# A change to a kernel

A Trainium2 kernel in raw Bass. Each change is traced through the code before it is run; then its result is given, and at the end why.

## The inputs

From the reference program:

~~~python
D_MODEL = 1024
BATCH = 1
SEQ = 256
DEPTH = 1
DEC_BATCH = 1
DEC_SEQ = 2048
PAST_LEN = 128
ATT_HEADS = 8
KV_HEADS = 2
HEAD_DIM = 64
GQA_GROUP = ATT_HEADS // KV_HEADS
ATT_W = ATT_HEADS * HEAD_DIM
WINDOW = 128
BLOCK = 128
N_BUCKETS = 32
MAX_DIST = 128
HY_CH = D_MODEL - ATT_W
SHORT_K = 3
FILTER_HIDDEN = 64
N_BANDS = 16
POS_DIM = 1 + 2 * N_BANDS
FAST_DECAY_PCT = 0.3
SLOW_DECAY_PCT = 1.5
DECAY_TARGET = 1e-2
IN_W = 3 * HY_CH + (ATT_HEADS + 2 * KV_HEADS) * HEAD_DIM
D_FF = -(-8 * D_MODEL // (3 * 256)) * 256
EPS = 1e-6
kernel_name = "hymba_style_hyena_window_gqa_encoder"
_drawn_inputs = setup_inputs
def setup_inputs(seed: int = 0) -> dict:
    key = jax.random.key(seed)
    ks = jax.random.split(key, 24)
    nrm = lambda k, shape, s: jax.random.normal(k, shape, jnp.float32) * s
    return {
        "x_prompt": nrm(ks[0], (BATCH, SEQ, D_MODEL), 1.0),
        "x_sample": nrm(ks[1], (DEC_BATCH, DEC_SEQ, D_MODEL), 1.0),
        "norm1": 1.0 + nrm(ks[2], (DEPTH, D_MODEL), 0.02),
        "w_in": nrm(ks[3], (DEPTH, D_MODEL, IN_W), D_MODEL ** -0.5),
        "conv_w": nrm(ks[4], (DEPTH, SHORT_K, 3 * HY_CH), SHORT_K ** -0.5),
        "conv_b": nrm(ks[5], (DEPTH, 3 * HY_CH), 0.02),
        "f_w1": nrm(ks[6], (DEPTH, POS_DIM, FILTER_HIDDEN), POS_DIM ** -0.5),
        "f_b1": nrm(ks[7], (DEPTH, FILTER_HIDDEN), 0.02),
        "f_freq": 1.0 + nrm(ks[8], (DEPTH, FILTER_HIDDEN), 0.02),
        "f_w2": nrm(ks[9], (DEPTH, FILTER_HIDDEN, FILTER_HIDDEN), FILTER_HIDDEN ** -0.5),
        "f_b2": nrm(ks[10], (DEPTH, FILTER_HIDDEN), 0.02),
        "f_w3": nrm(ks[11], (DEPTH, FILTER_HIDDEN, 2 * HY_CH), FILTER_HIDDEN ** -0.5),
        "hy_skip": nrm(ks[12], (DEPTH, HY_CH), 1.0),
        "q_gain": 1.0 + nrm(ks[13], (DEPTH, HEAD_DIM), 0.02),
        "k_gain": 1.0 + nrm(ks[14], (DEPTH, HEAD_DIM), 0.02),
        "sink": nrm(ks[15], (DEPTH, ATT_HEADS), 0.5),
        "rel_bias": nrm(ks[16], (N_BUCKETS, ATT_HEADS), 0.5),
        "hy_gain": 1.0 + nrm(ks[17], (DEPTH, HY_CH), 0.02),
        "at_gain": 1.0 + nrm(ks[18], (DEPTH, ATT_W), 0.02),
        "w_out": nrm(ks[19], (DEPTH, D_MODEL, D_MODEL), D_MODEL ** -0.5),
        "norm2": 1.0 + nrm(ks[20], (DEPTH, D_MODEL), 0.02),
        "w_gate_up": nrm(ks[21], (DEPTH, D_MODEL, 2 * D_FF), D_MODEL ** -0.5),
        "w_down": nrm(ks[22], (DEPTH, D_FF, D_MODEL), D_FF ** -0.5),
    }
def setup_inputs(seed=0):
    import zlib
    import numpy as np
    out = dict(_drawn_inputs(seed))
    spreads = {}
    factors = {'conv_b': 3.008,
     'f_b1': 3.137,
     'f_freq': 5.406,
     'f_b2': 2.736,
     'q_gain': 5.386,
     'k_gain': 5.625,
     'sink': 8.0,
     'hy_gain': 5.013,
     'at_gain': 5.449,
     'norm2': 5.226}
    for name, (base, spread) in spreads.items():
        noise = np.random.default_rng([zlib.crc32(name.encode()), seed]).standard_normal(out[name].shape)
        drawn = base * np.exp(spread * noise) if base else spread * noise
        out[name] = __import__('jax').numpy.asarray(drawn.astype(out[name].dtype))
    for name, factor in factors.items():
        out[name] = (out[name] * factor).astype(out[name].dtype)
    return out
~~~

## The kernel

This version passes the check below. Parts that the changes do not touch are left out, as marked.

~~~python
import math
from contextlib import ExitStack
import concourse.bass as bass
from concourse import mybir
P = 128
D = 1024
KT = D // P
LS, LP = 2048, 256
T = LS + LP
NTT = T // P
CH = 384
NCH = T // CH
HY = 512
CT = HY // P
HEADS, KVH, HD = 8, 2, 64
FF = 2816
FT = FF // P
N1, N2 = 128, 16
NOCT = P // 8
# ... lines 20 to 38 left out
    def sb(self, name, shape, dt=F32):
        return self.ctx.enter_context(self.nc.sbuf_tensor(f"{self.tag}_{name}", shape, dt))
    def ps(self, name, shape):
        return self.ctx.enter_context(self.nc.psum_tensor(f"{self.tag}_{name}", shape, F32))
    def sem(self, name):
        if self.spare:
            return self.spare.pop()
        self.own.append(self.ctx.enter_context(self.nc.semaphore(f"{self.tag}_{name}")))
        return self.own[-1]
# ... lines 48 to 61 left out
def triple(pe, out, still, moving, start, stop, goes_on=False):
    pe.matmul(out, still[0], moving[0], start=start, stop=False, skip_group_check=goes_on)
    pe.matmul(out, still[0], moving[1], start=False, stop=False, skip_group_check=goes_on)
    return pe.matmul(out, still[1], moving[0], start=False, stop=stop, skip_group_check=goes_on)
# ... lines 66 to 81 left out
class Place:
    def __init__(self, nc, tag, base):
        self.nc, self.tag, self.end = nc, tag, base
    def sb(self, name, shape, dt=F32):
        size = 4 * math.prod(shape[1:]) if dt != BF16 else 2 * math.prod(shape[1:])
        held = self.nc.alloc_sbuf_tensor_at(f"{self.tag}_{name}", shape, dt, offset=self.end)
        self.end += (size + 31) // 32 * 32
        return held
def front(nc, ctx, early, x, w_in, norm1, conv, gains, block_ones, ident_in, z, f_w1, f_w2, f_w3, f_cols, skip, decay, fwd, inv, p_fwd, p_inv, dft16,
# ... lines 91 to 94 left out
    HT = T // 2
# ... lines 96 to 158 left out
    def course(now, norm_rows, weights, turn, u_turn, first_half, second_half, evict):
# ... lines 160 to 170 left out
        for r in range(ROUNDS):
            end = units_of(r) - 1
# ... lines 173 to 182 left out
            for i in range(units_of(r)):
# ... lines 184 to 212 left out
                if i == end and r == ROUNDS - 1:
                    yield
                if i < end or r == ROUNDS - 1:
# ... lines 216 to 220 left out
    pr = Place(nc, "pr", SB0)
# ... lines 222 to 228 left out
    gbc_at = pr.end
# ... lines 230 to 236 left out
    cx_at = pr.end
    cx = pr.sb("cx", [P, 2, 2, CH + 2])
    ust_at = pr.end
    ust = pr.sb("ust", [P, 2, 3, P])
    g16 = pr.sb("g16", [P, 3, 2, P], F32R)
    fi = Place(nc, "fi", pr.end)
# ... lines 243 to 262 left out
    fs = Place(nc, "fs", pr.end)
    sa = fs.sb("a", [P, 2, 4, HY])
    sahi = fs.sb("ahi", [P, 2, 4, HY], F32R)
    salo = fs.sb("alo", [P, 2, 4, HY], F32R)
    sout = fs.sb("out", [P, 2, 2, HY])
    ur = Place(nc, "ur", fs.end)
# ... lines 269 to 271 left out
    uhi = ur.sb("uhi", [P, 2, HY], F32R)
    ulo = ur.sb("ulo", [P, 2, HY], F32R)
    ptable = ur.sb("ptable", [P, 2, 2, 2 * LP], F32R)
    qe = Place(nc, "pr", ur.end)
    oc = qe.sb("oc", [P, 2, CH])
# ... lines 277 to 294 stand in the diff
    ir = Place(nc, "ir", pr.end)
    iz = ir.sb("z", [P, 2, 2, HY])
    zhi = ir.sb("zhi", [P, 2, 2, HY], F32R)
    zlo = ir.sb("zlo", [P, 2, 2, HY], F32R)
    itab = ir.sb("table", [P, 2, 2, 2, P], F32R)
    rows_at = ir.end
    rows = ir.sb("rows", [P, 2, HY])
    bias = ir.sb("bias", [P, HEADS, CH])
    bias_end = ir.end
    kept_on = Place(nc, "am", qp.end)
    early_q = kept_on.sb("q", [P, HEADS, P])
    early_k = kept_on.sb("kk", [P, 2, 2, 2, T // 3], F32R)
    br = Place(nc, "br", qe.end - 4 * 2 * 2 * CH - 16928)
# ... lines 308 to 312 left out
    kvst = [Place(nc, "pr", at).sb(name, [P, 2, CH], F32R) for name, at in (("kvst_a", ust_at), ("kvst_b", gbc_at))]
    t_in, t_summed, t_out = r.sems("t_in", 2), r.sem("t_summed"), r.sems("t_out", 2)
    TP, TB = 28, 3
    blocks = Place(nc, "tw", 221408).sb("blocks", [P, TB, 4, P])
# ... lines 317 to 322 left out
    gen = held.ps("gen", [P, 4, 512])
# ... lines 324 to 345 left out
    g_in, a_in, a_high, a_low = f.dma_sem("g_in"), f.sems("a_in", 4), f.sem("a_high"), f.sem("a_low")
    eighths, out_a, out_v, k_stored = f.sem("eighths"), f.sem("out_a"), f.sem("out_v"), f.dma_sems("k_stored", 2)
    y = Room(nc, ctx, "hy")
    us_in, ut_in, ptable_in, pinv_in = y.sems("us_in", 2), y.dma_sems("ut_in", 2), y.dma_sem("ptable_in"), y.dma_sem("pinv_in")
    u_high, u_low, u_spectral, uo_re, uo_im = (y.sem(n) for n in ("u_high", "u_low", "u_spectral", "uo_re", "uo_im"))
    uo_stored, zo_stored, rows_stored = y.dma_sems("uo_stored", 2), y.dma_sems("zo_stored", 2), y.dma_sems("rows_stored", 2)
# ... lines 352 to 357 stand in the diff
    kv_stored = y.dma_sems("kv_stored", 2)
    masked, hot_in, row_sum, row_copied, row_out, fallen_in, flipped, bias_out = (
        y.sem(n) for n in ("masked", "hot_in", "row_sum", "row_copied", "row_out", "fallen_in", "flipped", "bias_out"))
    handed_on, q_first, k_first = y.sem("handed_on"), y.sem("q_first"), y.dma_sem("k_first")
    free_again = f.own + [*us_in, u_high, u_low, u_spectral, uo_re, uo_im, *ha_in, *hk_in, ha_high, ha_low, h_spectral, y_summed, y_high,
# ... lines 363 to 368 left out
        return xs[:, (GT * rd + j) % 5, 512 * h:512 * h + 512].rearrange("p (k c) -> p k c", k=4)
    mlp = gen[0:64, 0:3, 0:CH]
    NJ = NOCT + 2
    def whole(w):
# ... lines 373 to 378 stand in the diff
             first_u, u_step, product_step, return_step, first_z, z_step, eighth_parts, z_parts, opening):
        while now[0] < 2:
            yield
        wave(0, 0)
# ... lines 383 to 418 left out
        for t in range(NOCT):
# ... lines 420 to 432 left out
        for j in range(NJ + 2):
            if j < NJ:
# ... lines 435 to 452 left out
    def sync(sp, opening):
# ... lines 454 to 466 left out
        def bring_w(n):
# ... lines 468 to 474 left out
            for col, size, to in pieces if len(pieces) > 1 else ():
                sp.dma_start(raw[:, n % 2, :, to:to + size], w_in[:, :, col:col + size]).then_inc(raw_in[n % 2], 16)
        def constants():
            for dst, src in ((cw[:], conv), (gq[:], gains), (ones[:], block_ones)):
                sp.dma_start(dst, src).then_inc(consts, 16)
            for dst, src in ((zt[:], z), (w1[:], f_w1), (w2[:], f_w2), (cols[:], f_cols), (w3in[0:64, 0], f_w3[:, 0:HY]),
                             (w3in[0:64, 1], f_w3[:, HY:2 * HY]), (w3in[64:128, 1], f_w3[:, HY:2 * HY])):
                sp.dma_start(dst, src).then_inc(f_consts, 16)
# ... lines 483 to 504 left out
        def store(rd, i, c):
            g = rd - NG
            to = CH * (2 * g + c)
            if is_hyena(rd, i):
                k = x0_tile(i)
                sp.wait_ge(hyena_out, hyena_number(rd, i, c) + 1)
                for a0, a1, o in kept(rd, c):
                    sp.dma_start(x0_dram[k, :, to + a0:to + a1], cx[:, k % 2, c, a0 + o:a1 + o]).then_inc(x0_out[k % 2][c], 16)
            elif i < 6:
                m = query_number(rd, i, c)
                sp.wait_ge(normed, m + 1)
                sp.dma_start(qk_dram[i - 2, :, to:to + CH], oc[:, m % 2, :]).then_inc(q_out[m % 2], 16)
            elif i == 6:
                sp.wait_ge(k_low, 2 * g + c + 1)
                sp.dma_start(k2_dram[:, :, to:to + CH].rearrange("b p c -> p b c"), kvst[c][:].bitcast(F32)).then_inc(kv_stored[c], 16)
# ... lines 520 to 523 left out
        def bring_blocks(m):
# ... lines 525 to 529 left out
            for i in range(2):
                src = w_down[:, 2 * n + i, :].rearrange("p (h c) -> p h c", h=2)[:, :, o:o + P]
                sp.dma_start(blocks[:, m % TB, 2 * i:2 * i + 2], src).then_inc(t_in[m % 2], 16)
# ... lines 533 to 574 left out
        def eighth(t, c):
            if 2 * t + c + 4 < 2 * NOCT:
                bring_a(2 * t + c + 4)
        def bring_u(t):
            if t >= 2:
                sp.wait_ge(u_low, t - 1)
            src = u_samples[t] if t < N2 else u_rows[t * P:(t + 1) * P, :]
            sp.dma_start(us[:, t % 2, :], src).then_inc(us_in[t % 2], 16)
        def first_u():
            for s in range(2):
                sp.wait_ge(u_stored[s], 16 * NU // 2)
            bring_u(0)
            bring_u(1)
# ... lines 588 to 602 stand in the diff
                for s in range(2):
                    sp.wait_ge(k_stored[s], 8 * NOCT)
                bring_k(0)
                bring_k(1)
        def product_step(j):
# ... lines 608 to 610 left out
            elif 2 <= j < NOCT:
                bring_octet(j)
        def return_step(j):
            if -1 <= j < NJ - 3:
                bring_k(j + 3)
        def bring_z(t):
            if t >= 2:
# ... lines 618 to 625 stand in the diff
            if t + 2 < N2:
                bring_z(t + 2)
            if t == 0:
                sp.wait_ge(masked, 1)
                sp.dma_start(brow[0:32, :], rel_bias).then_inc(hot_in, 16)
# ... lines 631 to 659 left out
    def gpsimd(pool, opening):
# ... lines 661 to 672 left out
        def evict(rd, i, c):
            if rd < NG:
                sum_blocks(event(rd, i, c) - 2)
            if rd < NG and i % 2:
                n = CH + 2 if split_chunk(rd, c) else CH
                pool.wait_ge(hyena_out, hyena_number(rd, i, c) + 1)
                pool.tensor_tensor(cx[:, 1, c, 0:n], cx[:, 0, c, 0:n], cx[:, 1, c, 0:n], ALU.mult).then_inc(gated, 1)
        def wave(half, layer):
            if half == 0:
                if layer == 0:
                    pool.wait_ge(f_consts, 16 * 7)
                    pool.wait_ge(x_low, 8)
                    pool.tensor_tensor(w3[0:64, 0, :], w3in[0:64, 0, :], w3in[0:64, 1, :], ALU.add).then_inc(w3_sum, 1)
                    pool.tensor_tensor(w3[0:64, 1, :], w3in[0:64, 0, :], w3in[0:64, 1, :], ALU.subtract).then_inc(w3_sum, 1)
                    pool.tensor_scalar(w3[64:128, 0, :], w3in[64:128, 1, :], -1.0, None, ALU.mult).then_inc(w3_sum, 1)
# ... lines 688 to 691 left out
        def bring_table(t):
            if t < N2:
                pool.dma_start(table[:, t % 2].rearrange("p a b -> p (a b)"), fwd[t]).then_inc(table_in[t % 2], 16)
            else:
                k, n = (t - N2) // 2, t % 2
                for c in range(2):
                    o = c * LP + k * P
                    pool.dma_start(table[:, n, :, c * P:(c + 1) * P], p_fwd[:, n, :, o:o + P]).then_inc(table_in[n], 16)
        def store_part(w):
            pool.wait_ge(copied_a, w + 1)
            pool.wait_ge(copied_v, w + 1)
            if w < 2 * N2:
                dst = f_dram[w // 2, :, w % 2 * 2 * HY:(w % 2 + 1) * 2 * HY]
            else:
                dst = kp_dram[w - 2 * N2]
            pool.dma_start(dst, out[:, w % 2].rearrange("p a c -> p (a c)")).then_inc(stored[w % 2], 16)
# ... lines 708 to 721 left out
        def store_k(t):
            pool.wait_ge(out_a, t + 1)
            pool.wait_ge(out_v, t + 1)
            pool.dma_start(k_dram[t], sout[:, t % 2].rearrange("p a c -> p (a c)")).then_inc(k_stored[t % 2], 16)
        def eighth(t, c):
# ... lines 727 to 730 left out
            if t == 2:
                bring_ut(0)
                bring_ut(1)
                pool.dma_start(ptable[:], p_fwd).then_inc(ptable_in, 16)
        def bring_ut(t):
            pool.dma_start(ut[:, t % 2].rearrange("p a b -> p (a b)"), fwd[t]).then_inc(ut_in[t % 2], 16)
        def first_u():
            store_k(NOCT - 1)
        def store_u(t):
            pool.wait_ge(uo_re, t + 1)
            pool.wait_ge(uo_im, t + 1)
            pool.dma_start(a_dram[t], uo[:, t % 2].rearrange("p q c -> p (q c)")).then_inc(uo_stored[t % 2], 16)
        def u_step(t):
            if t + 2 < N2:
# ... lines 745 to 759 stand in the diff
        def store_z(o):
# ... lines 761 to 768 stand in the diff
            store_z(NJ - 2)
            bring_itab(0)
            bring_itab(1)
        def store_y(t):
# ... lines 773 to 791 left out
        pool.dma_start(g16[:], dft16).then_inc(g_in, 16)
# ... lines 793 to 796 left out
    def tensor(pe, opening):
# ... lines 798 to 807 left out
        def idle_turns(n):
            zeros = out[:, 0, 0, :].bitcast(BF16)
            for _ in range(n):
                pe.matmul(gen[:, 3, 0:CH], zeros[:, 0:P], zeros[:, P:P + CH], start=True, stop=True)
# ... lines 812 to 892 left out
        def wave(half, layer):
# ... lines 894 to 900 left out
            for c in range(3):
                a = slice(HT * half + CH * c, HT * half + CH * c + CH)
                last = pe.matmul(mlp[:, c, :], w2[:] if layer else w1[:], arg[:, a] if layer else zt[:, a], start=True, stop=True)
            last.then_inc(hidden, 1)
        def transform(w):
# ... lines 906 to 909 left out
            for c in range(2):
                if w:
                    pe.wait_ge((copied_a, copied_v)[c], w)
                o = slice(c * P, (c + 1) * P)
                triple(pe, gen[:, 2 + c, :], (table[:, t % 2, 0, o], table[:, t % 2, 1, o]),
                       (hhi[:, t % 2, w % 2], hlo[:, t % 2, w % 2]), True, True).then_inc(spectral, 1)
        def made_step(t):
            if 2 <= t < N2 + 2:
                transform(2 * (t - 2))
            if t < NTT:
# ... lines 920 to 925 left out
                for d in range(2):
                    last = triple(pe, gen[:, d, :], (fhi[:, t % 2], flo[:, t % 2]), (w3hi[:, d], w3lo[:, d]), True, True)
# ... lines 928 to 931 left out
        def prompt(k):
            pe.wait_ge(h_low, NTT)
            for c in range(2):
                pe.wait_ge((copied_a, copied_v)[c], 2 * N2 + k)
                for n in range(2):
                    pe.wait_ge(table_in[n], 16 * (N2 // 2) + 32 * (k + 1))
                    o = slice(c * P, (c + 1) * P)
                    last = triple(pe, gen[:, 2 + c, :], (table[:, n, 0, o], table[:, n, 1, o]), (hhi[:, n, c], hlo[:, n, c]), n == 0, n == 1)
                last.then_inc(spectral, 1)
        def eighth(t, c):
            if t == 0:
                pe.wait_ge(g_in, 16)
# ... lines 944 to 948 left out
            for n, (m, q) in enumerate((((0, 0), (2, 1)), ((1, 2), (0, 3)))[c]):
                last = triple(pe, gen[:, 2 * (t % 2) + c, :], (g16[:, m, 0], g16[:, m, 1]), (sahi[:, t % 2, q], salo[:, t % 2, q]), n == 0, n == 1)
            last.then_inc(eighths, 1)
        def u_step(t):
            if t < 2:
                pe.wait_ge(out_a, NOCT - 1 + t)
                pe.wait_ge(out_v, NOCT - 1 + t)
            pe.wait_ge(ut_in[t % 2], 16 * (t // 2) + 16)
            pe.wait_ge(u_low, t + 1)
            for c in range(2):
                if t >= 2:
                    pe.wait_ge((uo_re, uo_im)[c], t - 1)
                o = slice(c * P, (c + 1) * P)
                triple(pe, gen[:, 2 * (t % 2) + c, :], (ut[:, t % 2, 0, o], ut[:, t % 2, 1, o]), (uhi[:, t % 2], ulo[:, t % 2]), True, True).then_inc(u_spectral, 1)
        def product_step(j):
            if j == 0:
                pe.wait_ge(ptable_in, 16)
                pe.wait_ge(u_low, NTT)
                pe.wait_ge(uo_re, N2)
# ... lines 968 to 984 stand in the diff
                return
            pe.wait_ge(y_low, j + 1)
            if j == 0:
                pe.wait_ge(pinv_in, 16)
# ... lines 989 to 1002 stand in the diff
                pe.wait_ge(product, 2 * NJ)
                pe.wait_ge(z_copied, 2 * (NJ - 1))
            pe.wait_ge(itab_in[t % 2], 16 * (t // 2) + 16)
            pe.wait_ge(z_low, t + 1)
            if t >= 2:
                pe.wait_ge(rows_copied, t - 1)
            for c in range(2):
                last = triple(pe, gen[:, t % 2, :], (itab[:, t % 2, 0, c], itab[:, t % 2, 1, c]), (zhi[:, t % 2, c, :], zlo[:, t % 2, c, :]), c == 0, c == 1)
            last.then_inc(inverse_done, 1)
            if t == 2:
                pe.wait_ge(hot_in, 32)
                pe.matmul(gen[0:HEADS, 2, :], brow[:], hot[:], start=True, stop=True).then_inc(row_sum, 1)
            if 6 <= t < 6 + HEADS:
                turn_bias(t - 6)
        def turn_bias(n):
# ... lines 1018 to 1022 left out
            pe.matmul(gen[:, 2 + n % 2, 0:CH], fl[:], fallen[:, n, :], start=True, stop=True).then_inc(flipped, 1)
# ... lines 1024 to 1030 left out
    def scalar(act, opening):
        def norm(n):
# ... lines 1033 to 1039 left out
            act.activation(stat[:, n % 2, 1:2], stat[:, n % 2, 0:1], ACT.Sqrt, scale=1.0 / D, bias=eps[:]).then_inc(rooted, 1)
        def weights(n):
# ... lines 1042 to 1044 left out
            act.copy(whi[:, n % 2], raw[:, n % 2]).then_inc(w_high, 1)
        def turn(rd, j):
            q = turn_number(rd, j)
            if rd and j < 2:
                act.wait_ge(unit_done, 2 * first_unit(rd) - 1)
                if j == 0 and rd != NG:
                    act.copy(xhi[:, :, 0:1], xhi[:, :, GT * P:GT * P + 1].bitcast(F32)).then_inc(edge_high, 1)
# ... lines 1052 to 1056 left out
            elif j < GT:
                for h in range(2):
                    act.wait_ge(x_turned, 2 * q + h + 1)
                    act.copy(xs[:, n % 5, 512 * h:512 * h + 512], turned[:, h, :]).then_inc(x_copied, 1)
            for h in range(2):
# ... lines 1062 to 1067 left out
                if j == GT:
                    act.copy(xhi[:, 4 * h:4 * h + 4, GT * P + 1:GT * P + 2], got[:, :, 0:1]).then_inc(x_high, 1)
                else:
                    act.copy(xhi[:, 4 * h:4 * h + 4, place(rd, j):place(rd, j) + P], got).then_inc(x_high, 1)
        def u_turn(e):
            was = v_event(e - 3)
            if was is not None:
# ... lines 1075 to 1077 left out
                act.copy(v_part(kvst[c], 0), turned[:, c, 0:CH].rearrange("p (j g c) -> p j g c", j=3, g=2)).then_inc(v_high, 1)
# ... lines 1079 to 1084 left out
            act.copy(ust[:, m % 2], turned[:, m % 2, 0:CH].rearrange("p (j c) -> p j c", j=3)).then_inc(u_copied, 1)
        def root(m):
# ... lines 1087 to 1089 left out
            act.activation(rt[:, m % 2, :], turned[:, m % 2, 0:CH], ACT.Sqrt, scale=1.0 / HD, bias=eps[:]).then_inc(roots, 1)
        def evict(rd, i, c):
            act.wait_ge(unit_done, event(rd, i, c) + 1)
            if is_hyena(rd, i):
                n = CH + 2 if split_chunk(rd, c) else CH
                if rd < NG:
                    typ, k, m = i % 2, i // 2, 8 * rd + i // 2 * 2 + c
                    w, to = cw[:, typ, k, :], cx[:, typ, c, 0:n]
                    if m >= 2:
                        act.wait_ge((gated, u_turned)[typ], m - 1)
                else:
                    k = x0_tile(i)
                    w, to = cw[:, 2, k, :], cx[:, k % 2, c, 0:n]
# ... lines 1103 to 1108 left out
                act.activation(to, acc[:, c, 1:1 + n], ACT.Identity, bias=w[:, 3:4], scale=w[:, 1:2]).then_inc(centred, 1)
                return
            m, j = query_number(rd, i, c), other_number(rd, i, c)
            if j == 0:
                for s in range(2):
                    act.wait_ge(k_stored[s], 8 * NOCT)
                act.wait_ge(eighths, 2 * NOCT)
            if i == 7:
                sums_out(act)
                dst = vc[:, c, :]
                if rd > NG:
                    act.wait_ge(v_turned, 2 * (rd - NG) - 1 + c)
            else:
                dst = qc[:, m % 3, :]
# ... lines 1123 to 1127 left out
            if i < 7:
# ... lines 1129 to 1131 left out
                act.activation(sq[:, m % 2, :], dst, ACT.Square).then_inc(squared, 1)
            if 10 * (rd - NG) < m <= 10 * (rd - NG + 1):
                root(m - 1)
            if i == 7:
# ... lines 1136 to 1144 left out
                act.copy(kvst[c][:, 0, :], oc[:, c, :]).then_inc(k_high, 1)
        def wave(half, layer):
            if half == 0 and layer == 0:
                act.wait_ge(w3_sum, 4)
                act.copy(w3hi[:], w3[:]).then_inc(w3_high, 1)
        def wave_end(half, layer):
# ... lines 1151 to 1161 left out
            act.copy(feat[64:128, t, 0:1], feat[0:64, t, 0:1]).then_inc(feat_first, 1)
# ... lines 1163 to 1165 left out
        def feature_high(t):
            if t >= 2:
                act.wait_ge(made, t - 1)
            act.copy(fhi[:, t % 2, :], feat[:, t, :]).then_inc(f_high, 1)
        def part_out(w):
# ... lines 1171 to 1173 left out
            act.copy(out[:, w % 2, 0, :], gen[:, 2, :]).then_inc(copied_a, 1)
            if whole(w):
                act.wait_ge(spectral, 2 * w + 2)
                act.copy(out[:, w % 2, 1, :], gen[:, 3, :]).then_inc(copied_v, 1)
        def made_step(t):
            if t:
# ... lines 1180 to 1182 left out
                act.copy(hhi[:, (t - 1) % 2], h[:]).then_inc(h_high, 1)
# ... lines 1184 to 1192 left out
        def eighth_high(n):
            act.wait_ge(a_in[n % 4], 16 * (n // 4) + 16)
            if n >= 4:
                act.wait_ge(eighths, n - 3)
            o = slice(n % 2 * 2, n % 2 * 2 + 2)
            act.copy(sahi[:, n // 2 % 2, o], sa[:, n // 2 % 2, o]).then_inc(a_high, 1)
# ... lines 1199 to 1201 left out
        def eighth(t, c):
            if t + 1 < NOCT:
# ... lines 1204 to 1206 left out
            act.wait_ge(eighths, 2 * t + 1)
            if t >= 2:
                act.wait_ge(k_stored[t % 2], 16 * (t // 2))
            act.copy(sout[:, t % 2, 0, :], gen[:, 2 * (t % 2), :]).then_inc(out_a, 1)
        def u_part(t):
# ... lines 1212 to 1214 left out
            act.copy(uhi[:, t % 2], us[:, t % 2]).then_inc(u_high, 1)
        def first_u():
            u_part(0)
        def u_step(t):
            u_part(t + 1)
            act.wait_ge(u_spectral, 2 * t + 1)
            if t >= 2:
                act.wait_ge(uo_stored[t % 2], 16 * (t // 2))
            act.copy(uo[:, t % 2, 0, :], gen[:, 2 * (t % 2), :]).then_inc(uo_re, 1)
# ... lines 1224 to 1230 stand in the diff
        def y_part(j):
            act.wait_ge(y_summed, 2 * j + 2)
            if j == 0:
                for s in range(2):
# ... lines 1235 to 1244 stand in the diff
            if j == NJ - 2:
                y_part(NJ - 1)
            if j >= 1:
                o = j - 1
# ... lines 1249 to 1255 stand in the diff
            if t >= 2:
                act.wait_ge(inverse_done, t - 1)
            act.copy(zhi[:, t % 2], iz[:, t % 2]).then_inc(z_high, 1)
        def z_parts():
            z_part(0)
        def z_step(t):
# ... lines 1262 to 1266 left out
            act.copy(rows[:, t % 2, :], gen[:, t % 2, :]).then_inc(rows_copied, 1)
# ... lines 1268 to 1274 left out
    def vector(dve, opening):
        def norm(n):
# ... lines 1277 to 1281 left out
            dve.scalar_tensor_tensor(xs[:, n % 5, :], xs[:, n % 5, :], stat[:, n % 2, 2:3], gbc[:], ALU.mult, ALU.mult).then_inc(scaled, 1)
# ... lines 1283 to 1285 left out
        def turn(rd, j):
# ... lines 1287 to 1298 left out
            for h in range(2):
                got = turned_rows(rd, j, h)
                if j == GT:
                    o, got = slice(GT * P + 1, GT * P + 2), got[:, :, 0:1]
                else:
                    o = slice(place(rd, j), place(rd, j) + P)
                dve.wait_ge(x_high, 2 * q + h + 1)
                dve.tensor_tensor(xlo[:, 4 * h:4 * h + 4, o], got, xhi[:, 4 * h:4 * h + 4, o].bitcast(F32), ALU.subtract).then_inc(x_low, 1)
        def finish(m):
# ... lines 1308 to 1316 left out
            dve.scalar_tensor_tensor(oc[:, m % 2, :], qc[:, m % 3, :], gain, rt[:, m % 2, :], ALU.mult, ALU.mult).then_inc(normed, 1)
        def evict(rd, i, c):
            if is_hyena(rd, i):
# ... lines 1320 to 1322 left out
                w, to = cw[:, typ, k, :], cx[:, at, c, 0:n]
                dve.wait_ge(centred, j + 1)
                dve.scalar_tensor_tensor(to, acc[:, c, 0:n], w[:, 0:1], to, ALU.mult, ALU.add).then_inc(tapped, 1)
                dve.wait_ge(tapped, j + 1)
                dve.scalar_tensor_tensor(to, acc[:, c, 2:2 + n], w[:, 2:3], to, ALU.mult, ALU.add).then_inc(hyena_out, 1)
# ... lines 1328 to 1338 left out
        def wave(half, layer):
            if half == 0 and layer == 0:
                dve.wait_ge(consts, 16 * 3)
                dve.tensor_scalar(gq[:, 0:1], gq[:, 0:1], HD ** -0.5, None, ALU.mult).then_inc(gain_ready, 1)
# ... lines 1343 to 1347 left out
            dve.tensor_scalar(thirds(a), mlp, cols[:, 2 * layer:2 * layer + 1], cols[:, 1:2], ALU.add, ALU.mult).then_inc(phased, 1)
            dve.wait_ge(phased, n + 1)
            dve.tensor_scalar(w, a, 0.15915494309189535, ROUNDER, ALU.mult, ALU.add).then_inc(wrapped[half], 1)
            dve.wait_ge(wrapped[half], 4 * layer + 1)
            dve.tensor_scalar(w, w, -ROUNDER, None, ALU.add).then_inc(wrapped[half], 1)
        def wave_mid(half, layer):
# ... lines 1354 to 1358 left out
            dve.scalar_tensor_tensor(a, w, -TWO_PI_HI, a, ALU.mult, ALU.add).then_inc(wrapped[half], 1)
            dve.wait_ge(wrapped[half], 4 * layer + 3)
            dve.scalar_tensor_tensor(a, w, -TWO_PI_LO, a, ALU.mult, ALU.add).then_inc(wrapped[half], 1)
# ... lines 1362 to 1367 left out
        def part_out(w):
# ... lines 1369 to 1373 left out
            dve.tensor_copy(out[:, w % 2, 1, :], gen[:, 3, :]).then_inc(copied_v, 1)
# ... lines 1375 to 1379 left out
        def weigh_step(t):
# ... lines 1381 to 1383 left out
            if t < NTT:
# ... lines 1385 to 1388 left out
                dve.tensor_tensor(h[:, 0, :], gen[:, 0, :], dec[:, t % 2, :], ALU.mult).then_inc(weighed, 1)
                if t % N2 == 0:
                    dve.wait_ge(skip_in, 16)
                    dve.wait_ge(weighed, t + 1)
                    dve.tensor_tensor(h[0:1, 0, :], h[0:1, 0, :], skip_row[:], ALU.add)
                dve.tensor_tensor(h[:, 1, :], gen[:, 1, :], dec[:, t % 2, :], ALU.mult).then_inc(weighted, 1)
# ... lines 1395 to 1398 left out
        def eighth_low(n):
            s, o = n // 2 % 2, slice(n % 2 * 2, n % 2 * 2 + 2)
# ... lines 1401 to 1405 left out
        def eighth(t, c):
            if t + 1 < NOCT:
# ... lines 1408 to 1410 left out
            dve.wait_ge(eighths, 2 * t + 2)
            if t >= 2:
                dve.wait_ge(k_stored[t % 2], 16 * (t // 2))
            dve.tensor_copy(sout[:, t % 2, 1, :], gen[:, 2 * (t % 2) + 1, :]).then_inc(out_v, 1)
        def u_part(t):
            dve.wait_ge(u_high, t + 1)
            dve.tensor_tensor(ulo[:, t % 2], us[:, t % 2], uhi[:, t % 2].bitcast(F32), ALU.subtract).then_inc(u_low, 1)
        def first_u():
            u_part(0)
        def u_step(t):
            u_part(t + 1)
            dve.wait_ge(u_spectral, 2 * t + 2)
            if t >= 2:
                dve.wait_ge(uo_stored[t % 2], 16 * (t // 2))
            dve.tensor_copy(uo[:, t % 2, 1, :], gen[:, 2 * (t % 2) + 1, :]).then_inc(uo_im, 1)
            if t == N2 - 1:
                u_part(t + 2)
        def octet_low(t):
            dve.wait_ge(ha_high, t + 1)
# ... lines 1430 to 1448 stand in the diff
        def z_part(t):
            dve.wait_ge(z_high, t + 1)
            dve.tensor_tensor(zlo[:, t % 2], iz[:, t % 2], zhi[:, t % 2].bitcast(F32), ALU.subtract).then_inc(z_low, 1)
        def z_parts():
# ... lines 1453 to 1455 left out
        def z_step(t):
            if t + 1 < N2:
                z_part(t + 1)
            if t == 2:
                dve.wait_ge(row_sum, 1)
                dve.tensor_copy(rel[:], gen[0:HEADS, 2, :]).then_inc(row_copied, 1)
            if 6 <= t < 6 + HEADS:
                dve.wait_ge(flipped, t - 5)
                dve.tensor_copy(bias[:, t - 6, :], gen[:, 2 + t % 2, 0:CH]).then_inc(bias_out, 1)
# ... lines 1465 to 1519 left out
def mixers(nc, ctx, middle, spare, carried, steps, sink, w_hy, w_at, hy_gain, at_gain, qk_dram, k2_dram, v2_dram, y_rows, x0_dram, x, h_dram, norm2, xt_dram, used_up):
# ... lines 1521 to 1526 left out
        return P if n in (0, NS) else 0
# ... lines 1528 to 1560 left out
    z1.end = 82304
# ... lines 1562 to 1569 left out
    yhi, ylo = z3.sb("yhi", [P, 2, KT, P], F32R), z3.sb("ylo", [P, 2, KT, P], F32R)
# ... lines 1571 to 1617 left out
    def sync(sp):
        def bring_q(n):
# ... lines 1620 to 1624 left out
            to = q_next if n == 1 else q
            for d in range(2):
                sp.dma_start(to[64 * d:64 * d + 64], q_heads[:, :, n * P:(n + 1) * P]).then_inc(q_in, 16)
# ... lines 1628 to 1702 left out
    def gpsimd(pool):
# ... lines 1704 to 1713 left out
        def lay_out(n):
# ... lines 1715 to 1718 left out
            pool.tensor_copy(rdb[:], rd.to_broadcast([P, 4, 2, HD])).then_inc(laid_out, 1)
            pool.wait_ge(laid_out, n + 1)
        def scale(n):
            pool.wait_ge(rd_copied, n + 1)
            pool.wait_ge(outed, 2 * n + 2)
            pool.tensor_tensor(ao[:, n % 2], ao[:, n % 2], rdt[:], ALU.mult).then_inc(scaled, 1)
            pool.wait_ge(scaled, n + 1)
        def hyena_low(t):
# ... lines 1727 to 1729 left out
            pool.tensor_tensor(ylo[:, t % 2, 0:CT], yp[:], yhi[:, t % 2, 0:CT].bitcast(F32), ALU.subtract).then_inc(yh_low, 1)
# ... lines 1731 to 1799 left out
    def tensor(pe):
# ... lines 1801 to 1807 left out
        def score_head(n, h):
# ... lines 1809 to 1820 left out
            still, at = qs[:, n % 2, 2 * (h % 4) + h // 4, :], k0
            while at < k0 + nk:
                c, end = at // 6, min(k0 + nk, at // 6 * 6 + 6)
# ... lines 1824 to 2056 left out
    def vector(dve):
# ... lines 2058 to 2105 left out
        def add(t, a):
# ... lines 2107 to 2204 left out
def swiglu(nc, ctx, spare, done, xt_dram, xsum_dram, dsum_dram, h_dram, w_gate_up, w_down, y):
    NG, GT = 3, NTT // 3
    NC = FT // 2
    NQ = NG * NC
    WT = GT * P
    HT = WT // 2
# ... lines 2211 to 2220 left out
    EARLY, FIRST_LATE = 7, 1
    C11, C22, C12, C21 = range(4)
    TURN = {C11: 0, C22: 1, C21: 2, C12: 3}
    HELD = {C11: A11, C21: A12, C22: A22, C12: S3}
# ... lines 2225 to 2230 left out
    SUM_DOWN = {2: 3, 3: 0, 4: 1, 5: 2}
    BEFORE_ON = {0: 5 - NK, 1: 6 - NK, 2: 0, 3: 1, 4: 2, 5: 4, 6: 3}
    DR, AR = 3, 2
# ... lines 2234 to 2254 left out
    ahi = [at(f"ahi{i}", [P, HT], (130720, 68224)[i], F32R) for i in range(AR)]
    alo = [at(f"alo{i}", [P, HT], (132256, 227520)[i], F32R) for i in range(AR)]
# ... lines 2257 to 2309 left out
    def sync(sp):
# ... lines 2311 to 2368 left out
        def store_late(q, odd):
# ... lines 2370 to 2374 left out
            for i in range(2):
                dst = dsum_dram[2 * i:2 * i + 2, :, EARLY + n // 4, o:o + P]
                sp.dma_start(dst.rearrange("x p c -> p x c"), late[i][:]).then_inc(late_out, 16)
        def bring_d(q, k):
# ... lines 2379 to 2392 left out
            if k in RAW_DOWN:
                row, half = RAW_DOWN[k]
                src = w_down[:, f + row, 512 * half:512 * half + 512]
            else:
                src = dsum_dram[SUM_DOWN[k], :, q % NC, :]
# ... lines 2398 to 2604 left out
    def tensor(pe):
        def product(s, at):
# ... lines 2607 to 2787 left out
    def vector(dve):
        def corner(s, c):
# ... lines 2790 to 2798 left out
            to = acts[:, HELD[c]] if p else silu[c][:]
# ... lines 2800 to 2824 left out
        def add(q, k):
# ... lines 2826 to 2834 left out
            to = halves[half][:, :, o]
# ... lines 2836 to 2950 left out
def build(nc, given, y):
# ... lines 2952 to 2955 left out
    f_dram, k_dram = scratch(nc, "f_dram", (N2, P, 4 * HY)), scratch(nc, "k_dram", (NOCT, P, 2 * HY))
    kp_dram, row_dram = scratch(nc, "kp_dram", (2, P, 2 * HY)), scratch(nc, "row_dram", (HEADS, 512))
    a_dram, z_dram = scratch(nc, "a_dram", (N2, P, 2 * HY)), scratch(nc, "z_dram", (NOCT, P, 2 * HY))
# ... lines 2959 to 3001 left out
def _tables():
# ... lines 3003 to 3033 left out
    dft16 = parts(g)
# ... lines 3035 to 3079 left out
~~~

## The check

Each version is built for the chip and then run in the instruction-level simulator with its race detector on. The run must end, and the outputs must be finite and agree with the reference within bounds. A version can fail by a data race, a semaphore race, a deadlock, NaN or inf, wrong values, a read of memory that it has not written, or a refusal by the build. The simulator fills memory that was never written with NaN and refuses most reads of bytes that still belong to an earlier tile.

## Change 1, to the kernel above

~~~diff
--- before.py
+++ after.py
@@ -277,18 +277,21 @@
     vc = qe.sb("vc", [P, 2, CH])
     hs = Place(nc, "sp", pr.end)
     ha = hs.sb("a", [P, 2, 2, HY])
-    hk = hs.sb("k", [P, 2, 2, HY])
+    alo = Place(nc, "sp", hs.end - 4 * 2 * 2 * HY).sb("alo", [P, 2, 2, HY], F32R)
+    hk = hs.sb("k", [P, 2, 2, 2, HY])
     ahi = hs.sb("ahi", [P, 2, 2, HY], F32R)
-    alo = hs.sb("alo", [P, 2, 2, HY], F32R)
+    g4_at = hs.end
     pa = hs.sb("pa", [P, 2, HY])
     pb = hs.sb("pb", [P, 2, HY])
-    yf = hs.sb("yf", [P, 2, HY])
+    crossed = hs.sb("crossed", [P, 2, HY])
+    g4 = Place(nc, "sp", g4_at).sb("g4", [P, 3, 2, P], F32R)
     qp = Place(nc, "pr", hs.end)
     qc = qp.sb("qc", [P, 3, CH])
     sq = qp.sb("sq", [P, 2, CH])
     rt = qp.sb("rt", [P, 2, CH])
     he = Place(nc, "sp", fs.end)
     yhi = he.sb("yhi", [P, 2, 2, HY], F32R)
+    yf = Place(nc, "sp", he.end).sb("yf", [P, 2, 2, HY])
     ylo = he.sb("ylo", [P, 2, 2, HY], F32R)
     zo = he.sb("zo", [P, 2, 2, HY])
     pinv = he.sb("pinv", [P, 2, 2, 2, LP], F32R)
@@ -352,6 +355,7 @@
     ha_in, hk_in, ha_high, ha_low = y.sems("ha_in", 2), y.sems("hk_in", 2), y.sem("ha_high"), y.sem("ha_low")
     h_spectral, product, y_summed, y_high, y_low = (y.sem(n) for n in ("h_spectral", "product", "y_summed", "y_high", "y_low"))
     returned, z_copied = y.sem("returned"), y.sem("z_copied")
+    g_stacked, swapped = y.sem("g_stacked"), y.sem("swapped")
     z_in, z_high, z_low, itab_in = y.sems("z_in", 2), y.sem("z_high"), y.sem("z_low"), y.dma_sems("itab_in", 2)
     inverse_done, rows_copied = y.sem("inverse_done"), y.sem("rows_copied")
     k_high, k_low, v_high, v_low = (y.sem(n) for n in ("k_high", "k_low", "v_high", "v_low"))
@@ -373,6 +377,10 @@
         return w % 2 == 1 and w < 2 * N2
     def thirds(tile64):
         return tile64.rearrange("p (a c) -> p a c", a=3)
+    def quads(rows8, c):
+        return rows8.rearrange("(n h k) x -> h n k x", h=2, k=4)[c]
+    def z_stores(o):
+        return 16 + 64 * (o // 2) if o % 2 == 0 else 64 * (o // 2 + 1)
     def half_of(tile64, half):
         return tile64[:, HT * half:HT * half + HT]
     def side(now, wave, wave_mid, wave_end, made_step, weigh_step, prompt, first_eighth, eighth,
@@ -588,15 +596,21 @@
         def bring_k(j):
             if j >= 2:
                 sp.wait_ge(product, 2 * j - 2)
-            src = kp_dram[j] if j < 2 else k_dram[j - 2]
-            sp.dma_start(hk[:, j % 2].rearrange("p q c -> p (q c)"), src).then_inc(hk_in[j % 2], 16)
+            if j < 2:
+                sp.dma_start(hk[:, j, 0].rearrange("p q c -> p (q c)"), kp_dram[j]).then_inc(hk_in[j], 16)
+                return
+            for c in range(2):
+                for d in range(2):
+                    sp.dma_start(hk[64 * d:64 * d + 64, j % 2, c].rearrange("p q c -> p (q c)"), quads(k_dram[j - 2], c)).then_inc(hk_in[j % 2], 16)
         def bring_octet(t):
             if t == 0:
                 for s in range(2):
                     sp.wait_ge(uo_stored[s], 8 * N2)
             if t >= 2:
-                sp.wait_ge(ha_low, t - 1)
-            sp.dma_start(ha[:, t % 2].rearrange("p q c -> p (q c)"), a_dram[:, 8 * t:8 * t + 8, :]).then_inc(ha_in[t % 2], 16)
+                sp.wait_ge(h_spectral, 2 * t + 2)
+            for c in range(2):
+                for d in range(2):
+                    sp.dma_start(ha[64 * d:64 * d + 64, t % 2, c], a_dram[:, 8 * t + 4 * c:8 * t + 4 * c + 4, HY * d:HY * d + HY]).then_inc(ha_in[t % 2], 16)
         def u_step(t):
             bring_u(t + 2)
             if t == N2 - 2:
@@ -618,8 +632,8 @@
                 sp.wait_ge(z_low, t - 1)
             sp.dma_start(iz[:, t % 2].rearrange("p q c -> p (q c)"), z_dram[:, 8 * t:8 * t + 8, :]).then_inc(z_in[t % 2], 16)
         def first_z():
-            sp.wait_ge(zo_stored[0], 16 * 9)
-            sp.wait_ge(zo_stored[1], 16 * 8)
+            for o in (NJ - 2, NJ - 3):
+                sp.wait_ge(zo_stored[o % 2], z_stores(o))
             bring_z(0)
             bring_z(1)
         def z_step(t):
@@ -745,15 +759,34 @@
                 pool.wait_ge(u_spectral, 2 * t + 2)
                 bring_ut(t + 2)
             store_u(t)
+            if t == 0:
+                pool.wait_ge(eighths, 2 * NOCT)
+                rows4 = dft16.rearrange("(n h k) m s c -> h n k (m s c)", h=2, k=4)[0]
+                for d in range(2):
+                    pool.dma_start(g4[64 * d:64 * d + 64].rearrange("p m s c -> p (m s c)"), rows4).then_inc(g_in, 16)
+            if t == 4:
+                pool.wait_ge(g_in, 16 * 3)
+                for way in range(2):
+                    for a, b in ((0, 0), (0, 1), (1, 0), (1, 1)):
+                        m = 0 if a == b else (1, 2)[(a + way) % 2]
+                        rows64 = slice(64 * a, 64 * a + 64)
+                        to = g16[rows64, way, :, 64 * b:64 * b + 64].rearrange("p s (k c) -> p s k c", c=4)
+                        pool.tensor_copy(to, g4[rows64, m].bitcast(F32).rearrange("p s (k c) -> p s k c", c=8)[:, :, :, 0:4]).then_inc(g_stacked, 1)
         def product_step(j):
+            if j == 0:
+                for d in range(2):
+                    pool.wait_ge(uo_stored[d], 8 * N2)
             if j == 1:
                 pool.wait_ge(h_spectral, 4)
                 pool.dma_start(pinv[:], p_inv).then_inc(pinv_in, 16)
             pool.wait_ge(product, 2 * j + 2)
-            if j:
-                pool.wait_ge(y_low, j)
-            pool.tensor_tensor(yf[:, 0, :], pa[:, 0, :], pb[:, 1, :], ALU.subtract).then_inc(y_summed, 1)
-            pool.tensor_tensor(yf[:, 1, :], pa[:, 1, :], pb[:, 0, :], ALU.add).then_inc(y_summed, 1)
+            if j >= 2:
+                pool.wait_ge(returned, 2 * j - 2)
+                for c in range(2):
+                    pool.tensor_tensor(yf[:, j % 2, c, :], pa[:, c, :], pb[:, c, :], ALU.add).then_inc(y_summed, 1)
+                return
+            pool.tensor_tensor(yf[:, j, 0, :], pa[:, 0, :], pb[:, 1, :], ALU.subtract).then_inc(y_summed, 1)
+            pool.tensor_tensor(yf[:, j, 1, :], pa[:, 1, :], pb[:, 0, :], ALU.add).then_inc(y_summed, 1)
         def return_step(j):
             if j >= 2:
                 store_z(j - 2)
@@ -761,8 +794,10 @@
             pool.wait_ge(z_copied, 2 * o + 2)
             if o == 0:
                 pool.dma_start(y_rows[LS:T].rearrange("(q p) c -> p q c", p=P), zo[:, 0]).then_inc(zo_stored[0], 16)
-            else:
-                pool.dma_start(z_dram[o - 1], zo[:, o % 2].rearrange("p q c -> p (q c)")).then_inc(zo_stored[o % 2], 16)
+                return
+            for c in range(2):
+                for d in range(2):
+                    pool.dma_start(quads(z_dram[o - 1], c)[:, :, HY * d:HY * d + HY], zo[64 * d:64 * d + 64, o % 2, c]).then_inc(zo_stored[o % 2], 16)
         def bring_itab(t):
             pool.dma_start(itab[:, t % 2].rearrange("p a b c -> p (a b c)"), inv[t]).then_inc(itab_in[t % 2], 16)
         def first_z():
@@ -968,17 +1003,18 @@
                 pe.wait_ge(uo_im, N2)
             if j >= 2:
                 pe.wait_ge(ha_low, j - 1)
+                pe.wait_ge(product, 2 * j)
+                if j == 2:
+                    pe.wait_ge(g_stacked, 8)
+                for c in range(2):
+                    triple(pe, gen[:, c, :], (g16[:, 0, 0], g16[:, 0, 1]), (ahi[:, j % 2, c], alo[:, j % 2, c]), True, True).then_inc(h_spectral, 1)
+                return
             for c in range(2):
                 if j:
                     pe.wait_ge(product, 2 * j - 1 + c)
                 for n in range(2):
-                    if j < 2:
-                        o = slice(c * LP + j * P, c * LP + (j + 1) * P)
-                        still, moving = (ptable[:, n, 0, o], ptable[:, n, 1, o]), (uhi[:, n], ulo[:, n])
-                    else:
-                        m, q = (((0, 0), (2, 1)), ((1, 0), (0, 1)))[c][n]
-                        still, moving = (g16[:, m, 0], g16[:, m, 1]), (ahi[:, j % 2, q], alo[:, j % 2, q])
-                    last = triple(pe, gen[:, c, :], still, moving, n == 0, n == 1)
+                    o = slice(c * LP + j * P, c * LP + (j + 1) * P)
+                    last = triple(pe, gen[:, c, :], (ptable[:, n, 0, o], ptable[:, n, 1, o]), (uhi[:, n], ulo[:, n]), n == 0, n == 1)
                 last.then_inc(h_spectral, 1)
         def return_step(j):
             if j < 0:
@@ -989,14 +1025,13 @@
             for c in range(2):
                 if j >= 2:
                     pe.wait_ge(z_copied, 2 * (j - 2) + c + 1)
-                for n in range(2):
-                    if j < 2:
+                if j < 2:
+                    for n in range(2):
                         o = slice(c * P, (c + 1) * P)
                         last = triple(pe, gen[:, 2 + c, :], (pinv[:, j, n, 0, o], pinv[:, j, n, 1, o]), (yhi[:, j % 2, n], ylo[:, j % 2, n]),
                                       j + n == 0, j + n == 2)
-                    else:
-                        m, q = (((0, 0), (1, 1)), ((2, 0), (0, 1)))[c][n]
-                        last = triple(pe, gen[:, 2 + c, :], (g16[:, m, 0], g16[:, m, 1]), (yhi[:, j % 2, q], ylo[:, j % 2, q]), n == 0, n == 1)
+                else:
+                    last = triple(pe, gen[:, 2 + c, :], (g16[:, 1, 0], g16[:, 1, 1]), (yhi[:, j % 2, c], ylo[:, j % 2, c]), True, True)
                 last.then_inc(returned, 1)
         def z_step(t):
             if t < 2:
@@ -1224,7 +1259,7 @@
             if t == N2 - 1:
                 u_part(t + 2)
         def octet_high(t):
-            act.wait_ge(ha_in[t % 2], 16 * (t // 2) + 16)
+            act.wait_ge(ha_in[t % 2], 64 * (t // 2) + 64)
             if t >= 2:
                 act.wait_ge(h_spectral, 2 * t + 2)
             act.copy(ahi[:, t % 2], ha[:, t % 2]).then_inc(ha_high, 1)
@@ -1235,10 +1270,15 @@
                     act.wait_ge(uo_stored[s], 8 * N2)
             if j >= 2:
                 act.wait_ge(returned, 2 * j - 2)
-            act.copy(yhi[:, j % 2], yf[:]).then_inc(y_high, 1)
+            act.copy(yhi[:, j % 2], yf[:, j % 2]).then_inc(y_high, 1)
         def product_step(j):
             if j:
                 y_part(j - 1)
+            if j >= 2:
+                act.wait_ge(h_spectral, 2 * j + 2)
+                act.wait_ge(product, 2 * j)
+                act.activation(crossed[0:64], gen[64:128, 0:2, :], ACT.Copy, scale=-1.0).then_inc(swapped, 1)
+                act.copy(crossed[64:128], gen[0:64, 0:2, :]).then_inc(swapped, 1)
             if 1 <= j < NJ - 1:
                 octet_high(j - 1)
         def return_step(j):
@@ -1249,7 +1289,7 @@
                 for c in range(2):
                     act.wait_ge(returned, 2 * j + c + 1)
                     if o >= 2:
-                        act.wait_ge(zo_stored[o % 2], 16 * (o // 2))
+                        act.wait_ge(zo_stored[o % 2], z_stores(o - 2))
                     act.copy(zo[:, o % 2, c, :], gen[:, 2 + c, :]).then_inc(z_copied, 1)
         def z_part(t):
             act.wait_ge(z_in[t % 2], 16 * (t // 2) + 16)
@@ -1430,19 +1470,28 @@
             dve.tensor_tensor(alo[:, t % 2], ha[:, t % 2], ahi[:, t % 2].bitcast(F32), ALU.subtract).then_inc(ha_low, 1)
         def y_part(j):
             dve.wait_ge(y_high, j + 1)
-            dve.tensor_tensor(ylo[:, j % 2], yf[:], yhi[:, j % 2].bitcast(F32), ALU.subtract).then_inc(y_low, 1)
+            dve.tensor_tensor(ylo[:, j % 2], yf[:, j % 2], yhi[:, j % 2].bitcast(F32), ALU.subtract).then_inc(y_low, 1)
         def product_step(j):
-            if j:
-                y_part(j - 1)
-            if 1 <= j < NJ - 1:
+            if j < 2:
+                if j:
+                    y_part(j - 1)
+                    octet_low(j - 1)
+                    dve.wait_ge(y_summed, 2 * j)
+                dve.wait_ge(hk_in[j % 2], 16)
+                for c, dst in enumerate((pa, pb)):
+                    dve.wait_ge(h_spectral, 2 * j + c + 1)
+                    by = gen[:, c:c + 1, :].to_broadcast([P, 2, HY])
+                    dve.tensor_tensor(dst[:], hk[:, j, 0], by, ALU.mult).then_inc(product, 1)
+                return
+            dve.wait_ge(hk_in[j % 2], 64 * (j // 2) + 16)
+            dve.wait_ge(y_summed, 2 * j)
+            dve.wait_ge(h_spectral, 2 * j + 2)
+            dve.tensor_tensor(pa[:], hk[:, j % 2, :, 0], gen[:, 0:2, :], ALU.mult).then_inc(product, 1)
+            y_part(j - 1)
+            dve.wait_ge(swapped, 2 * j - 2)
+            dve.tensor_tensor(pb[:], hk[:, j % 2, :, 1], crossed[:], ALU.mult).then_inc(product, 1)
+            if j < NJ - 1:
                 octet_low(j - 1)
-            dve.wait_ge(hk_in[j % 2], 16 * (j // 2) + 16)
-            if j:
-                dve.wait_ge(y_summed, 2 * j)
-            for c, dst in enumerate((pa, pb)):
-                dve.wait_ge(h_spectral, 2 * j + c + 1)
-                by = gen[:, c:c + 1, :].to_broadcast([P, 2, HY])
-                dve.tensor_tensor(dst[:], hk[:, j % 2], by, ALU.mult).then_inc(product, 1)
         def return_step(j):
             if j == NJ - 2:
                 y_part(NJ - 1)
~~~

### Trace

1. Hunks in order.
- Layout: `alo` now lies on `ha`; `hk` doubles to [P,2,2,2,HY]; new `crossed`; `g4` lies on `pa`; `yf` gets two slots and lies on `ylo`.
- New semaphores `g_stacked`, `swapped`; helpers `quads`, `z_stores`.
- SP: `bring_k` and `bring_octet` issue four DMAs each; `bring_octet` waits on `h_spectral`; `first_z` uses `z_stores`.
- Pool: loads `g4` at t=0, rewrites `g16[:, 0:2]` at t=4, new sums into `yf`, four stores in `store_z`.
- PE: one triple per bank for j>=2, waits on `product`, `g_stacked`.
- ACT: count 64 on `ha_in`, two new reads of `gen[.., 0:2, :]` into `crossed`, `z_stores(o - 2)`.
- DVE: `product_step` split into j<2 and j>=2; `pa` from `gen[:, 0:2, :]`, `pb` from `crossed`.

2. Space. NOCT=16, NJ=18. Old `hs`: ha, hk, ahi, alo at 8192 each, pa, pb, yf at 4096 each: 45056 bytes. New: ha 8192, hk 16384, ahi 8192, pa, pb, crossed 4096 each: 45056. `qp` does not move. `g4` is 4*3*2*128 = 3072 bytes, inside `pa`'s 4096. `yf` takes `he.end` without advancing it. No address outside these rooms shifts.

3. `hk_in` counts. j=0,1 add 16 each; later loads add 64. Slot 0 after j=2: 80; the wait is `64 * (j // 2) + 16` = 80. j=3: 80. j=17: 16+8*64 = 528, wait 64*8+16 = 528. Can the next load fill an earlier count? `bring_k(j)` waits `product >= 2j-2`, which needs both products of step j-2, issued after DVE's wait for that slot. Closed by that line.

4. `ha` under two names. `octet_high(t)` waits 64*(t//2)+64: 64, 64, 128, up to 512 at t=15, matching four DMAs per octet. `octet_low(t)` writes `alo[:, t%2]` in place over `ha`. PE reads it in step j=t+2, and `h_spectral` reaches 2j+2 = 2t+6 after that step. `bring_octet(t)` overwrites octet t-2's slot, needing 2(t-2)+6 = 2t+2: exactly `sp.wait_ge(h_spectral, 2 * t + 2)`. t=2: 6; t=15: 32. The reuse is ordered. `ha` is rewritten by DMA each trip before ACT reads it; `alo` is written by DVE before `pe.wait_ge(ha_low, j - 1)` passes.

5. `z_stores`. o=0 adds 16 on slot 0, others 64. Slot 0 after o=2: 80 = 16+64*1. Slot 1 after o=1: 64; o=15: 512 = 64*8. o=16: 528. `first_z` waits 528 on slot 0 and 512 on slot 1; ACT's `z_stores(o - 2)` gives 16 at o=2, 64 at o=3. All agree with the stores issued.

6. `g4` and `g16`. `g_in` is 16 from the first load, plus two DMAs: 48 = `16 * 3`. PE's wait for 16 precedes its `eighths` increments, and the new DMAs follow `pool.wait_ge(eighths, 2 * NOCT)`, so 16 has one meaning. The same wait covers PE's last reads of old `g16`. Eight copies give `g_stacked` 8. `g4` starts at pr.end+8192+16384+8192 = +32768, inside `salo` (32768 to 49151), read last by PE's eighths: covered by the same wait. DVE's first `pa` write waits `h_spectral >= 1`; PE step 0 waits `uo_re >= N2`, and ACT's copy at t=15 waits `uo_stored[1] >= 112`, the store of t=13, issued by Pool after the t=4 copies. That chain rests on DMA issue after Pool compute, and is weaker than a direct wait on `g_stacked`; it stays a minor doubt.

7. `yf` on `ylo`. `ylo` starts at fs.end+8192, within `ur`, whose first declarations are left out (lines 269 to 271). The new `pool.wait_ge(uo_stored[d], 8 * N2)` covers `uo`. For j>=2 Pool overwrites slot j%2 after `returned >= 2j-2`, reached when PE's return step j-2 ends (2(j-2)+2). The removed `y_low` wait is implied, since that PE step waited `y_low >= j-1`. DVE's in-place write follows `y_high >= j+1`, so ACT has read `yf` first.

8. `crossed` in SBUF. ACT step j writes after `product >= 2j`, so `pb` of step j-1 has read it. `swapped` after step j is 2(j-1); DVE waits `2 * j - 2`: 2 at j=2, 32 at j=17. Both halves are written before the read. The operands are legal: one PSUM input, start partitions 0 and 64, Copy with an immediate scale. DVE's `pb` has two SBUF inputs, both from partition 0.

9. May PE overwrite banks 0,1 while they are read? Step j+1 waits `product >= 2j+2`; the second product follows the `swapped` wait, so ACT's reads are complete. At j=2, `product >= 4` covers step 1. Closed.

10. Are ACT's and DVE's reads of banks 0,1 kept apart in step j? Take j=2.
- ACT: `wait_ge(h_spectral, 6)`, `wait_ge(product, 4)`, then reads `gen[64:128, 0:2, :]` and `gen[0:64, 0:2, :]`.
- DVE: `hk_in[0] >= 80`, `y_summed >= 4`, `h_spectral >= 6`, then `pa` reads `gen[:, 0:2, :]` on all 128 partitions and raises `product` to 5.
ACT's count 2j = 4 is met by step 1; it would have to be 2j+1 to follow `pa`. DVE waits on `swapped` only after `pa`. ACT's earlier `y_part(1)` waits `y_summed >= 4`, which depends on `product >= 4` only, and `returned` comes from PE, whose return step j-1 or earlier needs `y_low` counts no higher than those DVE issues around this step; `y_part(j-1)` on ACT waits `returned >= 2j-4`, return step j-3. No path leads from `pa` to ACT's reads. In the other direction DVE's `pa` waits on nothing ACT raises in step j. Both engines are released by the same increment, `h_spectral` = 2j+2, for j = 2 to 17.

11. Is read against read harmless? The Trainium skill, "PSUM — Partial Sum Buffer", states that a ScalarE read and a VectorE read on one bank and quadrant at once raise the collision error and return wrong data. ACT's first read covers quadrants 2,3 and its second 0,1 of banks 0 and 1; DVE covers all four of both. The old code had DVE alone on these banks in `product_step`, and in `eighth` and `u_step` ACT and DVE take different banks (`2*(t%2)` and `2*(t%2)+1`). This is a new unordered bank conflict on sixteen trips.

12. Deadlock. DVE waits `swapped`, ACT needs `h_spectral` 2j+2 and `product` 2j; PE needs `ha_low >= j-1`, raised in DVE step j-1, after ACT's `octet_high(j-2)` in step j-1. `bring_octet(j)` waits for PE step j only. The order of steps in `side` is left out; the printed waits form no cycle.

13. Values. `a_dram` rows stack as (d, n, k): real on partitions 0:64, imaginary on 64:128. `crossed` = (−Im, Re), so pa+pb gives Re·Kr − Im·Ki above and Im·Kr + Re·Ki below, the complex product. Block signs for way 0: (0,1) takes m=1, (1,0) takes m=2. The old forward step used m=2 on the imaginary operand for the real output; as stationary rows a=1, columns b=0, that is m=2. It agrees; way 1 swaps them, as the old inverse did. The `dft16` table is left out.

14. Weighing. Counts, aliases and signs close. The fault that stands is step 10: nothing orders ACT's reads of `gen[.., 0:2, :]` against DVE's `pa` read, and the order is missing on every schedule, first at j=2. The `g4`/`pa` chain of step 6 would come earlier but is only possible, and is of the same kind. The forecast is a PSUM bank conflict reported as a race.

Verdict before the run: it fails with a data race (chance of passing: 22 in 100).

### Result

The version failed with a data race.

~~~text
RaceCondition: Single-core race (core 0)
WRITE(sp_pa_101) without proper synchronization with prior op READ(sp_g4_104) which is Pool instruction #241, but this WRITE is only synchronized with Pool instructions through #220.
Prior Instruction I-3396 :  PL TensorCopy out=[dt.float32r@pr_g16_65_set+256:[[768, 64], [128, 2], [1, 64]]] in=[dt.float32@sp_g4_104_set:[[768, 64], [8, 32], [1, 4]]]  update:S[hy_g_stacked]++1
Current Instruction I-29437 : DVE TensorTensor wait:S[hy_h_spectral]>=1 out=[dt.float32@sp_pa_101_set:[[1024, 128], [1, 1024]]] in=[dt.float32@sp_k_99_set:[[4096, 128], [1, 1024]], dt.float32@pr_gen_set:[[2048, 128], [0, 2], [1, 512]]] op=AluOpType.mult  update:S[hy_product]++1
~~~

## Trying a fix

Step 6 named it: Pool #241 reads `g4` while DVE I-29437, holding only `h_spectral` >= 1 and Pool through #220, writes `pa` there. DVE needs `g_stacked` 8 before that write. Step 10's separate chip hazard is mended as well: ACT waits for `product` 2j+1.

~~~diff
--- before.py
+++ after.py
@@ -1277,5 +1277,5 @@
             if j >= 2:
                 act.wait_ge(h_spectral, 2 * j + 2)
-                act.wait_ge(product, 2 * j)
+                act.wait_ge(product, 2 * j + 1)
                 act.activation(crossed[0:64], gen[64:128, 0:2, :], ACT.Copy, scale=-1.0).then_inc(swapped, 1)
                 act.copy(crossed[64:128], gen[0:64, 0:2, :]).then_inc(swapped, 1)
@@ -1478,4 +1478,5 @@
                     octet_low(j - 1)
                     dve.wait_ge(y_summed, 2 * j)
+                dve.wait_ge(g_stacked, 8)
                 dve.wait_ge(hk_in[j % 2], 16)
                 for c, dst in enumerate((pa, pb)):
~~~

The eight copies raise `g_stacked` to 8, so DVE's first `pa` write follows every read of `g4`. Pool issues them in its fourth u step without waiting for a product. ACT now waits for `pa` of its own step, which waits on nothing that ACT raises later, so no cycle appears. No space moves. The remaining risk is a hidden fault in the reused bytes or in left-out lines; the printed counts agree, so passing is likely. Chance of passing: 83 in 100.

The patched version passed the check.

The run confirms that `g_stacked` 8 before the `pa` write cures the reported fault; it was not run on a chip. The wait at `j == 1` is redundant. No run tested ACT's new wait alone, so the check does not prove it necessary. "Pool issues them in its fourth u step" is false: `t == 4` is the fifth.

## Why change 1 failed

The message puts the write after Pool instructions only through #220, so the path through `store_u(13)` gave no order: a DMA that Pool issues later does not show that earlier Pool compute is complete. Before the change no `g4` lay on `pa`.

The Trainium skill, "GPSIMD Engine Reference", says completion gates what waits on the instruction's semaphore and does not hold back the next Pool instruction; whether the write ever overtakes the read on a chip was not run.

The trace in hindsight. The verdict was right, but by a wrong cause: steps 10 and 14 forecast the PSUM conflict at j=2. Step 6 traced the real pair with correct counts (48, 8, 112), then dismissed it.

Step 6, "a minor doubt": it is the reported race. Step 14, "Counts, aliases and signs close" and "only possible": the `g4`/`pa` alias is unordered and is met at j=0. Step 7, "The removed `y_low` wait is implied": that wait asked for j, and the PE wait named there shows only j-1, which is all that two slots need.

Step 10's gap is real in the changed code, and the patched version closes it; whether the checker would report it was not shown. Steps 7, 12 and 13, and the patch's claim that no cycle appears, rested on left-out lines.

To carry over. When a change lays a new buffer over another buffer's bytes, check that the next writer of those bytes on another engine waits, directly or through a chain, for an increment that comes only after the new buffer's last reads are complete. A DMA that Pool merely issues after the compute instructions that read does not by itself supply that order.
